# A change to a kernel

A Trainium2 kernel in raw Bass. Each change is traced through the code before it is run; then its result is given, and at the end why.

## The inputs

From the reference program:

~~~python
D_MODEL = 2048
BATCH = 1
SEQ = 256
DEPTH = 1
CHUNK = 64
Q_BLOCK = 128
ROPE_THETA = 10000.0
EPS = 1e-6
DA_HEADS = 8
DA_HEAD_DIM = 128
DA_V_DIM = 2 * DA_HEAD_DIM
DA_QK_WIDTH = DA_HEADS * 2 * DA_HEAD_DIM
DA_WIDTH = DA_HEADS * DA_V_DIM
RW_HEAD_DIM = 64
RW_HEADS = D_MODEL // RW_HEAD_DIM
RW_WIDTH = RW_HEADS * RW_HEAD_DIM
RW_DECAY_RANK = max(32, int(round(math.sqrt(D_MODEL) * 1.8 / 32)) * 32)
RW_AAA_RANK = max(32, int(round(math.sqrt(D_MODEL) * 1.8 / 32)) * 32)
RW_GATE_RANK = max(32, int(round(0.6 * D_MODEL ** 0.8 / 32)) * 32)
RW_GN_EPS = 1e-5 * RW_HEAD_DIM
RW_TOTAL = 3 * RW_WIDTH + RW_DECAY_RANK + RW_AAA_RANK + RW_GATE_RANK
D_FF = -(-8 * D_MODEL // (3 * 256)) * 256
OFF_DA_Q = 0
OFF_DA_K = OFF_DA_Q + DA_QK_WIDTH
OFF_DA_V = OFF_DA_K + DA_QK_WIDTH
OFF_RW = OFF_DA_V + DA_WIDTH
OFF_GATE = OFF_RW + RW_TOTAL
N_IN = OFF_GATE + 2 * D_MODEL
HEAD_DIM = 64
S5_CH = D_MODEL // 4
S5_GROUP = 16
S5_NG = S5_CH // S5_GROUP
S5_P = 64
NSA_KV = 4
def setup_inputs(seed=0):
    out = dict(first_inputs(seed))
    for name, value in second_inputs(seed + 1).items():
        if name != "x":
            out[name + "_2"] = value
    return out
def setup_inputs(seed=0):
    import zlib
    import numpy as np
    out = dict(_drawn_inputs(seed))
    spreads = {}
    factors = {'b_gate': 8.0,
     'rw_w_up': 4.356,
     'rw_k_k': 8.106,
     'rw_ln_b': 8.0,
     's5_lambda_re_2': 64.0,
     's5_lambda_im_2': 64.0,
     's5_log_dt_2': 64.0,
     's5_b_re_2': 64.0,
     's5_b_im_2': 64.0,
     's5_c_re_2': 64.0,
     's5_c_im_2': 64.0,
     's5_b_glu_2': 64.0,
     'nsa_cmp_pos_2': 35.389,
     'rel_bias_2': 6.234,
     'ffn_conv_b_2': 34.545,
     'ln_g_2': 8.275,
     'ln_b_2': 8.452}
    for name, (base, spread) in spreads.items():
        noise = np.random.default_rng([zlib.crc32(name.encode()), seed]).standard_normal(out[name].shape)
        drawn = base * np.exp(spread * noise) if base else spread * noise
        out[name] = __import__('jax').numpy.asarray(drawn.astype(out[name].dtype))
    for name, factor in factors.items():
        out[name] = (out[name] * factor).astype(out[name].dtype)
    return out
~~~

## The kernel

This version passes the check below. Parts that the changes do not touch are left out, as marked.

~~~python
import math
from contextlib import ExitStack
import numpy as np
import concourse.bass as bass
from concourse import mybir
F32 = mybir.dt.float32
ALU = mybir.AluOpType
ACT = mybir.ActivationFunctionType
AX = mybir.AxisListType
P = 128
D = 2048
T = 256
DB = D // P
D_FF = 5632
FB = D_FF // P
# ... lines 16 to 23 left out
EPS = 1e-6
DA_EPS = 1e-5
GN_EPS = 1e-5 * 64
LN_EPS = 1e-5
LAMBDA_INIT = 0.8 - 0.6 * math.exp(-0.3 * 0)
ALPHA = 2.0 ** 0.25
NEG = -1e30
ARENA = 19328
RING = 4
# ... lines 33 to 47 left out
        self.name, self.units, self.slots, self.blocks, self.layout = name, units, slots, blocks, layout
        self.slot, self.bank, self.store = slot, bank, store
def plan():
    slot = bank = store = 0
    out = {}
    for name, units, slots, blocks, layout in STAGES:
# ... lines 54 to 58 left out
PLAN, N_SLOTS, N_STORED = plan()
# ... lines 60 to 83 left out
def constants():
# ... lines 85 to 99 left out
    half = 64
# ... lines 101 to 141 left out
def build(nc, t_in, t_out):
    ctx = ExitStack()
    with ctx:
        def sb(name, shape):
            return ctx.enter_context(nc.sbuf_tensor(name, shape, F32))
# ... lines 147 to 149 left out
        def sem(name):
            if name not in sems:
                sems[name] = ctx.enter_context(nc.semaphore(name))
            return sems[name]
        ring = sb("weight_ring", [P, RING, SLOT])
        xT = sb("xT", [P, DB, T])
        hT = sb("hT", [P, DB, T])
        yT = sb("yT", [P, DB, T])
# ... lines 158 to 161 left out
        small = sb("small", [P, 64])
        psg = [ctx.enter_context(nc.psum_tensor(f"product_bank{i}", [P, 512], F32)) for i in range(4)]
        pm = [ctx.enter_context(nc.psum_tensor(f"mixer_bank{i}", [P, 512], F32)) for i in range(4)]
        def const(name):
            a, b = CONST_AT[name]
            return consts[:, a:b]
        def norm_param(name):
            n = NORMS.index(name)
            return params[:, 16 * n:16 * n + 16]
# ... lines 171 to 180 left out
        units = scratch("units", [N_STORED, P, 512])
# ... lines 182 to 187 left out
        w_ready = [sem(f"weight_slot{s}_ready") for s in range(RING)]
        w_used = sem("weight_slots_used")
        bank_free = [sem(f"product_bank{s}_free") for s in range(4)]
        stored = [sem(f"out_stage{s}_stored") for s in range(RING)]
        def stream_weights(sp):
# ... lines 193 to 195 left out
            with sp.Fori(1, turns) as i:
                for s in range(RING):
                    g = sp.snap(i * RING + s)
                    used = sp.snap(i * RING + (s - RING + 1))
# ... lines 200 to 202 left out
            for g in range(turns * RING, N_SLOTS):
                sp.wait_ge(w_used, g - RING + 1)
                sp.dma_start(ring[:, g % RING, :], weights[g, :, :]).then_inc(w_ready[g % RING], 16)
# ... lines 206 to 208 left out
        def weave(products_, mixer, every):
            for n, _ in enumerate(mixer):
                for _ in range(every(n) if callable(every) else every):
                    next(products_, None)
            run(products_)
# ... lines 214 to 222 stand in the diff
                    return
                for u in range(4 * first):
                    body(0, u)
                with eng.Fori(first, st.units // 4) as i:
                    for j in range(4):
                        body(i, j)
            return over
# ... lines 230 to 238 stand in the diff
            def unit(i, j):
                b = (st.bank + j) % 4
                bank = psg[b]
                wait(pe, bank_free[b], i + (st.bank + j) // 4)
                for n in range(slots):
                    q = st.slot + (j // per_slot) * slots + n
                    s = q % RING
                    if j % per_slot == 0:
                        pe.wait_ge(w_ready[s], 16 * slots * i + 16 * (q // RING + 1))
                    cols = 256 * per_slot
                    w = ring[:, s, 0:st.blocks * cols].rearrange("p (k n) -> p k n", n=cols)
                    w = w[:, :, (j % per_slot) * 256:(j % per_slot) * 256 + 256]
# ... lines 251 to 256 stand in the diff
                                lhs, rhs = src[:, kk, half * P:half * P + P], w[:, k, :]
                            out = bank[:, half * T:half * T + T]
                            first = kk == 0 and (slots == 1 or half == 0)
                            mm = pe.matmul(out, lhs, rhs, start=first, stop=kk == slots * st.blocks - 1,
# ... lines 261 to 267 stand in the diff
                pe.wait_ge(sem(ready), count)
            for u in range(st.units):
                b, s = (st.bank + u) % 4, (st.slot + u) % RING
                wait(pe, bank_free[b], (st.bank + u) // 4)
                pe.wait_ge(w_ready[s], 16 * ((st.slot + u) // RING + 1))
                w = ring[:, s, :].rearrange("p (k n) -> p k n", n=256)
                for half in range(2):
                    for k in range(16):
                        if st.layout == "T":
                            lhs, rhs = w[:, k, half * P:half * P + P], src[:, k, :]
                        else:
                            lhs, rhs = src[:, k, half * P:half * P + P], w[:, k, :]
                        mm = pe.matmul(psg[b][:, half * T:half * T + T], lhs, rhs, start=k == 0, stop=k == 15)
                        if k == 7 or (k == 15 and half == 0):
# ... lines 282 to 284 left out
        def unit_done(eng, st, i, j):
            slots, per_slot = int(max(1, st.slots)), max(1, int(1 / st.slots))
            eng.wait_ge(w_used, i * 4 * slots + st.slot + (j // per_slot + 1) * slots)
        def store_units(act, name):
            st = PLAN[name]
            def unit(i, j):
                b, o = (st.bank + j) % 4, (st.store + j) % RING
                unit_done(act, st, i, j)
                wait(act, stored[o], 16 * i + 16 * ((st.store + j) // RING))
                act.activation(ostage[:, o, :], psg[b][:, :], ACT.Copy).then_inc(bank_free[b], 1)
                act.wait_ge(bank_free[b], i + (st.bank + j) // 4 + 1)
                row = i * 4 + (st.store + j)
                act.dma_start(units[bass.ds(row, 1), :, :].rearrange("o p n -> p (o n)") if not isinstance(row, int)
                              else units[row, :, :], ostage[:, o, :]).then_inc(stored[o], 16)
            groups(act, st)(unit)
        def store_quarters(act, name):
            st = PLAN[name]
            for u in range(st.units):
# ... lines 303 to 307 left out
                wait(act, stored[o], 16 * ((st.store + u) // RING))
                act.activation(ostage[:, o, :], psg[b][:, :], ACT.Copy).then_inc(bank_free[b], 1)
                act.wait_ge(bank_free[b], (st.bank + u) // 4 + 1)
                act.dma_start(units[st.store + u, :, :], ostage[:, o, :]).then_inc(stored[o], 16)
                yield
        def stage_stored(eng, name):
            st = PLAN[name]
            end = st.store + st.units
            for o in range(RING):
                wait(eng, stored[o], 16 * ((end - o + RING - 1) // RING))
        def load_inputs(pool):
            pool.dma_start(xT[:, :, :], t_in["xT"]).then_inc(sem("x_loaded"), 16)
            pool.dma_start(consts[:, :], t_in["consts"]).then_inc(sem("consts_loaded"), 16)
            pool.dma_start(params[:, :], t_in["params"]).then_inc(sem("params_loaded"), 16)
            pool.memset(small[:, 0:1], EPS)
            pool.memset(small[:, 1:2], DA_EPS)
# ... lines 324 to 407 stand in the diff
         rw["kp"], rw["Kt"], rw["rk"], rw["d"], rw["keep1"], rw["L1"]) = carve(
            256, 256, 512, 2 * RW_PW, 2 * 3 * 257, 768, 256, 256, 256,
            256, 256, 256, 256, 256, 256, 256, 256, 256,
# ... lines 411 to 418 left out
        def all_kept(eng):
            for s in range(2):
                eng.wait_ge(sem(f"rw1_keeps{s}"), KEPT * RW_TILES // 2)
# ... lines 422 to 424 left out
        def rw1_pool(pool):
# ... lines 426 to 428 left out
            pool.dma_start(arena[:, 4096:4096 + 512], units[lo, :, :]).then_inc(sem("lora_loaded"), 16)
            pool.dma_start(rw["gl"], units[lo + 1, :, :]).then_inc(sem("lora_loaded"), 16)
# ... lines 431 to 444 left out
        def rw1_dve(dve):
# ... lines 446 to 448 left out
            for n, (buf, mu) in enumerate([(rw["wl"], "mu_wl"), (rw["al"], "mu_al"),
# ... lines 450 to 455 left out
                last = dve.scalar_tensor_tensor(buf, rw["d"], misc(mu), buf, ALU.mult, ALU.add)
            last.then_inc(sem("lora_mixed"), 1)
# ... lines 458 to 529 left out
        def rw1_act(act):
# ... lines 531 to 533 left out
            def keep_tile(i, s):
# ... lines 535 to 541 left out
                for par in range(2):
                    src = rw_L[s][64 * par:64 * par + 64, :].rearrange("p (u t) -> p u t", u=4)
                    act.dma_start(lu[row, par, :, :, :], src).then_inc(stored_, 16)
            def tile(i, s):
# ... lines 546 to 553 left out
                act.activation(rw_keep[s][:, a:z], pm[1][:, 0:256], ACT.Copy).then_inc(sem("rw1_sigmoids"), 1)
                act.wait_ge(sem("rw1_kk_raw"), b1)
                act.activation(rw["sq"], rw["kk"], ACT.Square).then_inc(sem("rw1_kk_sq"), 1)
                yield
                act.wait_ge(sem("rw1_kk_sum"), b1)
                act.activation(rw["nrm"], pm[0][:, 0:256], ACT.Sqrt).then_inc(sem("rw1_norm"), 1)
# ... lines 560 to 562 left out
                act.activation(rw["Pinv"], rw["cum"], ACT.Exp, scale=-1.0).then_inc(sem("rw1_powers"), 1)
# ... lines 564 to 626 left out
        def inv_dve(dve):
            all_kept(dve)
            L = inv_L.rearrange("p (s t) -> p s t", s=C)
            M = inv_M.rearrange("p (c t) -> p c t", c=C)
# ... lines 631 to 635 left out
            for t in range(1, C):
# ... lines 637 to 640 left out
                last = dve.reduce_sum(M[:, 0:t, t:t + 1], tmp, AX.X)
# ... lines 642 to 686 left out
        def rw2_pe(pe):
            def group(n):
                for c in range(NCH):
# ... lines 690 to 697 left out
                    def by_rows(terms):
                        seen = set()
                        for rows in (0, 1):
                            if rows:
                                pe.drain()
                            for r, quadrant, out, lhs, rhs in terms:
                                if r == rows:
                                    last = pe.matmul(out, lhs, rhs, start=quadrant not in seen, stop=True,
# ... lines 706 to 781 left out
        def rw2_dve(dve):
            def group(n):
# ... lines 784 to 799 left out
                for pair in range(GT // 2):
# ... lines 801 to 811 left out
                    for h in range(2):
# ... lines 813 to 820 left out
                        last = dve.tensor_tensor(obT[:, b, :], d, kept_all("g", g), ALU.mult)
# ... lines 822 to 833 left out
        def da_pool(pool):
            stage_stored(pool, "v")
            for h in range(DA_HEADS):
# ... lines 837 to 841 left out
                for c, row in enumerate([PLAN["qk"].store + h, PLAN["qk"].store + 8 + h, PLAN["v"].store + h]):
                    pool.dma_start(dain[:, s, c, :], units[row, :, :]).then_inc(sem(f"da_in{s}"), 16)
        def da_pe(pe):
# ... lines 845 to 847 left out
            pe.matmul(pm[0][:, 0:2], const("ones"), da_st[:, 0:2], start=True, stop=True).then_inc(sem("lam_sum"), 1)
            pe.wait_ge(sem("lam_done"), 1)
            def head(i, s):
# ... lines 851 to 866 left out
                pe.transpose(pm[2][:, 256:384], da_p[:, 128:256], const("identity")).then_inc(sem("attn_turned"), 1)
# ... lines 868 to 884 left out
        def da_dve(dve):
# ... lines 886 to 893 left out
            def head(i, s):
# ... lines 895 to 897 left out
                two = lambda v: v.rearrange("p (m t) -> p m t", m=2)
# ... lines 899 to 909 left out
                S = da_s.rearrange("p (m n) -> p m n", m=2)
# ... lines 911 to 927 left out
                for qb, (a, z) in enumerate([(0, 256), (256, 384)]):
                    last = dve.scalar_tensor_tensor(da_p[:, a:z], S[:, 1, a:z], da_st[:, 12 + qb:13 + qb], da_t[:, a:z],
                                                    ALU.mult, ALU.add)
                last.then_inc(sem("attn_probs"), 1)
# ... lines 932 to 937 left out
                for e in range(2):
                    o = oaT[:, 2 * h + e, :] if isinstance(h, int) else \
                        arena[:, bass.ds(h * 512 + e * 256, 256)]
                    last = dve.scalar_tensor_tensor(o, pm[3][:, e * T:e * T + T], da_st[:, 14 + e:15 + e], da_r,
                                                    ALU.mult, ALU.mult)
                last.then_inc(sem("attn_head_done"), 1)
# ... lines 944 to 946 left out
        def da_act(act):
            act.wait_ge(sem("lam_sum"), 1)
            act.activation(da_st[:, 2:4], pm[0][:, 0:2], ACT.Exp).then_inc(sem("lam_exp"), 1)
            def head(i, s):
# ... lines 951 to 953 left out
                S = da_s.rearrange("p (m n) -> p m n", m=2)
                for qb, (a, z) in enumerate([(0, 256), (256, 384)]):
                    for m in range(2):
                        n = 2 * qb + m
                        act.activation(S[:, m, a:z], S[:, m, a:z], ACT.Exp, scale=float(P) ** -0.5,
                                       bias=da_st[:, 4 + n:5 + n], accum_out=da_st[:, 8 + n:9 + n])
# ... lines 960 to 962 left out
                act.activation(da_pt, pm[2][:, 0:384], ACT.Copy).then_inc(sem("attn_pt"), 1)
                yield
                act.wait_ge(sem("attn_out"), h1)
                act.activation(da_sq, pm[3][:, :], ACT.Square).then_inc(sem("da_sq"), 1)
# ... lines 967 to 974 left out
        mixT = hT[:, :, :]
# ... lines 976 to 982 left out
        def branch_a_act(act):
            st = PLAN["branch_a"]
            act.wait_ge(w_used, PLAN["gates"].slot + 16)
            for u in range(8):
# ... lines 987 to 991 left out
                act.activation(mixT[:, 2 * u:2 * u + 2, :], psg[b][:, :].rearrange("p (h t) -> p h t", h=2), ACT.Copy)\
                    .then_inc(bank_free[b], 1)
                yield
            act.drain().then_inc(sem("branch_a_ready"), 1)
        def gates_dve(dve):
# ... lines 997 to 1007 left out
            for u in range(8):
# ... lines 1009 to 1012 left out
                dve.tensor_tensor(g, psg[b][:, :].rearrange("p (h t) -> p h t", h=2), g, ALU.mult).then_inc(bank_free[b], 1)
                dve.drain()
                dve.tensor_tensor(mix, mix, g, ALU.add)
            dve.drain().then_inc(sem("mix_ready"), 1)
# ... lines 1017 to 1021 left out
        fT = arena[:, 0:FB * T].rearrange("p (b t) -> p b t", b=FB)
        silu = carve(4 * T, at=16384)[0].rearrange("p (s t) -> p s t", s=4)
        def ffn_act(act):
            st = PLAN["ffn_in"]
            def unit(i, j):
                b = (st.bank + j) % 4
                unit_done(act, st, i, j)
                u = 4 * i + j
                if not (isinstance(u, int) and u < 4):
                    act.wait_ge(sem("ffn_mul"), u - 3)
                act.activation(silu[:, j % 4, :], psg[b][:, 0:T], ACT.Silu).then_inc(sem("ffn_silu"), 1)
# ... lines 1033 to 1037 left out
        def ffn_dve(dve):
            st = PLAN["ffn_in"]
            def unit(i, j):
                b = (st.bank + j) % 4
                dve.wait_ge(sem("ffn_silu"), 4 * i + j + 1)
                u = 4 * i + j
                dst = fT[:, u, :] if isinstance(u, int) else arena[:, bass.ds(u * T, T)]
                dve.tensor_tensor(dst, silu[:, j % 4, :], psg[b][:, T:2 * T], ALU.mult)
                dve.drain().then_inc(bank_free[b], 1)
                dve.nop().then_inc(sem("ffn_mul"), 1)
# ... lines 1048 to 1052 left out
            dve.drain().then_inc(sem("ffn_ready"), 1)
        def mem_pool(pool):
            pool.wait_ge(w_used, PLAN["ffn_in"].slot + PLAN["ffn_in"].units)
            pool.dma_start(hT[:, :, :], t_in["memT"]).then_inc(sem("mem_loaded"), 16)
        ST = 16
        (s5_u, s5_Er, s5_Ei, s5_x, s5_q, s5_w, _, s5_more) = carve(1024, 4096, 4096, 2048, 16 * 24, 2048, 4608, 1024)
        s5_t = yT.rearrange("p b t -> p (b t)")
        s5q = s5_q.rearrange("p (n b) -> p n b", b=16)
        s5_BC = [half[:, n:n + 512] for half in (s5_t[:, 2048:3072], s5_more) for n in (0, 512)]
        s5_wglu = s5_w.rearrange("p (k n) -> p k n", k=4)
        uT = s5_u.rearrange("p (b t) -> p b t", b=4)
        s5yT, s5zT = hT[:, 8:12, :], hT[:, 12:16, :]
        Er, Ei = s5_Er.rearrange("p (b t) -> p b t", b=ST), s5_Ei.rearrange("p (b t) -> p b t", b=ST)
        SQ = ["delta", "mag", "th", "k", "r", "rc", "sin", "cos", "ar1", "ai", "den", "cr", "ci", "nci", "a", "b",
              "pr", "pi"]
# ... lines 1068 to 1074 stand in the diff
                pool.dma_start(s5_u[:, 512 * n:512 * n + 512], units[PLAN["u5"].store + n, :, :]).then_inc(sem("s5_u_in"), 16)
            for i in range(ST):
                if i == 7:
                    sb_pool(pool)
                if i >= 4:
# ... lines 1080 to 1086 stand in the diff
            act.activation(q5("sin"), q5("r"), ACT.Sin)
            act.activation(q5("cos"), q5("rc"), ACT.Sin).then_inc(sem("s5_trig"), 1)
        def s5_act(act):
            for n in range(3 * ST + 2):
# ... lines 1091 to 1096 left out
            for n in range(4):
                act.wait_ge(sem("s5_glu_sum"), n + 1)
                act.activation(s5yT[:, n, :], pm[n % 2][:, 0:T], ACT.Sigmoid, bias=misc("s5_b_glu")[:, n:n + 1])\
                    .then_inc(sem("s5_glu"), 1)
            yield
        def s5_dve(dve):
# ... lines 1103 to 1177 left out
            X = [s5_x[:, 256 * n:256 * n + 256] for n in range(8)]
# ... lines 1179 to 1183 left out
            for i in range(ST):
# ... lines 1185 to 1210 left out
                S = s5_t[:, 3072 + 512 * (i % 2):3072 + 512 * (i % 2) + 512]
# ... lines 1212 to 1219 left out
                stt(S[:, T:2 * T], S[:, T:2 * T], -1.0, t2, ALU.mult, ALU.subtract).then_inc(sem("s5_states"), 1)
# ... lines 1221 to 1225 left out
            for n in range(4):
                dve.wait_ge(sem("s5_glu"), n + 1)
                last = tt(hT[:, n, :], s5zT[:, n, :], s5yT[:, n, :], ALU.mult)
            last.then_inc(sem("s5_done"), 1)
            yield
        def s5_pe(pe):
# ... lines 1232 to 1240 left out
            def outputs(i):
# ... lines 1242 to 1245 left out
                S = s5_t[:, 3072 + 512 * (i % 2):3072 + 512 * (i % 2) + 512]
# ... lines 1247 to 1281 left out
        def sb_pool(pool):
            stage_stored(pool, "sv")
            for n in range(4):
                pool.dma_start(sb_in[:, 512 * n:512 * n + 512], units[PLAN["sqk"].store + n, :, :]).then_inc(sem("sb_in"), 16)
            for n in range(2):
                pool.dma_start(sb_v[:, 512 * n:512 * n + 512], units[PLAN["sv"].store + n, :, :]).then_inc(sem("sb_in"), 16)
# ... lines 1288 to 1316 left out
        def sb_act(act):
            def output(h):
                r, b = slice(64 * (h % 2), 64 * (h % 2) + 64), h // 2
                act.wait_ge(sem("attn_out"), SB_AT + h + 1)
                act.activation(hT[r, 4 + b, :], pm[3][r, 0:256], ACT.Copy).then_inc(sem("attn_head_done"), 1)
# ... lines 1322 to 1339 left out
        def sb_dve(dve):
            for h in range(SB_HEADS):
# ... lines 1342 to 1356 left out
                dve.tensor_tensor(sb_w, sb_w, const("past_mask"), ALU.mult).then_inc(sem("attn_probs"), 1)
# ... lines 1358 to 1378 left out
        def nsa_pool(pool):
# ... lines 1380 to 1386 left out
            for j in range(2):
                u = units[PLAN["nkc"].store + j, :, :]
                for par in range(2):
                    src = u[64 * par:64 * par + 64, :].rearrange("p (g t) -> p g t", g=2)
# ... lines 1391 to 1393 left out
                for par in range(2):
                    src = u[64 * par:64 * par + 64, :].rearrange("p (g t) -> p g t", g=2)
# ... lines 1396 to 1411 left out
        def nsa_pe(pe):
# ... lines 1413 to 1438 left out
            for b in range(4):
                done = PLAN["ng"].bank + 1
                pe.wait_ge(bank_free[b], (done - b + 3) // 4)
# ... lines 1442 to 1488 left out
        def nsa_act(act):
# ... lines 1490 to 1493 left out
            for j in range(2):
                act.activation(n_H[:, 60 * j:60 * j + 60], pm[3][:, 64 * j:64 * j + 60], ACT.Gelu_apprx_tanh,
                               bias=n_pos[:, j:j + 1])
# ... lines 1497 to 1516 left out
            for h in range(NH):
# ... lines 1518 to 1528 left out
                act.activation(hT[r, 8 + b, :], bank[0][r, 0:256], ACT.Copy).then_inc(sem("attn_head_done"), 1)
        def nsa_dve(dve):
# ... lines 1531 to 1541 left out
            for h in range(NH):
# ... lines 1543 to 1572 left out
                for w in range(2):
                    for qb, (a, z) in enumerate([(256, 384), (0, 256)]):
                        v = n_s[:, 384 * w + a:384 * w + z]
                        dve.tensor_scalar(v, v, n_st[:, 24 + 2 * w + qb:25 + 2 * w + qb], None, ALU.mult)
                for qb in range(2):
                    v = n_cs[:, 16 * qb:16 * qb + 15]
                    last = dve.tensor_scalar(v, v, n_st[:, 28 + qb:29 + qb], None, ALU.mult)
                last.then_inc(sem("attn_probs"), 1)
        XH = 4
        (x_q, x_k, x_v, x_s, x_pt, x_st) = carve(1024, 1024, 1024, 512, 512, 8)
# ... lines 1583 to 1589 stand in the diff
        def xa_pe(pe):
            pe.wait_ge(sem("xa_in"), 96)
            for h in range(XH):
# ... lines 1593 to 1597 left out
                for kb in range(2):
                    for qb in range(2):
                        mm = pe.transpose(pm[1][:, kb * T + qb * P:kb * T + qb * P + P],
                                          x_s[:, qb * T + kb * P:qb * T + kb * P + P], const("identity"))
# ... lines 1602 to 1609 left out
        def xa_act(act):
            sc = float(P) ** -0.5
            for h in range(XH):
                act.wait_ge(sem("attn_max"), XA_SOFT_AT + h + 1)
                for qb in range(2):
                    act.activation(x_s[:, qb * T:qb * T + T], pm[0][:, qb * T:qb * T + T], ACT.Exp, scale=sc,
                                   bias=x_st[:, 2 + qb:3 + qb], accum_out=x_st[:, 4 + qb:5 + qb])
                act.drain().then_inc(sem("attn_exp"), 1)
                act.wait_ge(sem("attn_turned"), XA_SOFT_AT + h + 1)
                act.activation(x_pt, pm[1][:, :], ACT.Copy).then_inc(sem("attn_pt"), 1)
                act.wait_ge(sem("attn_out"), XA_AT + h + 1)
                act.activation(xoT[:, h, :], pm[2][:, 0:T], ACT.Copy).then_inc(sem("attn_head_done"), 1)
        def xa_dve(dve):
            for h in range(XH):
# ... lines 1624 to 1628 left out
                dve.reciprocal(x_st[:, 4:6], x_st[:, 4:6])
                dve.drain()
                for qb in range(2):
                    v = x_s[:, qb * T:qb * T + T]
                    last = dve.tensor_scalar(v, v, x_st[:, 4 + qb:5 + qb], None, ALU.mult)
                last.then_inc(sem("attn_probs"), 1)
        CV_AT = FB * T
        (cv_p, cv_u, cv_t, cv_g) = carve(352, 4 * 516, 2 * 512, 2 * 256, at=CV_AT)
        cvu = cv_u.rearrange("p (s h t) -> p s h t", s=4, h=2)
# ... lines 1638 to 1644 stand in the diff
            act.wait_ge(sem("conv_zero"), 1)
            def unit(i, j):
                u = 4 * i + j
                b = (st.bank + j) % 4
                unit_done(act, st, i, j)
                if not (isinstance(u, int) and u < 4):
                    act.wait_ge(sem("conv_read"), u - 3)
                act.activation(cvu[:, j % 4, :, 2:258], psg[b][:, :].rearrange("p (h t) -> p h t", h=2), ACT.Copy)\
                    .then_inc(bank_free[b], 1)
                act.wait_ge(sem("conv_done"), u + 1)
                act.activation(cvg[:, j % 2, :], cvt[:, j % 2, 1, :], ACT.Gelu_apprx_tanh).then_inc(sem("conv_gelu"), 1)
            for u in range(4):
                unit(0, u)
            with act.Fori(1, st.units // 4) as i:
                for j in range(4):
# ... lines 1660 to 1666 stand in the diff
                u = 4 * i + j
                b = (st.bank + j) % 4
                dve.wait_ge(bank_free[b], i + (st.bank + j) // 4 + 1)
                col = lambda h, k: cv_p[:, 8 * u + 4 * h + k:8 * u + 4 * h + k + 1] if isinstance(u, int) else \
                    arena[:, bass.ds(u * 8 + (CV_AT + 4 * h + k), 1)]
                U, V = cvu[:, j % 4, :, :], cvt[:, j % 2, :, :]
                for h in range(2):
                    dve.tensor_scalar(V[:, h, :], U[:, h, 2:258], col(h, 2), col(h, 3), ALU.mult, ALU.add)
                dve.drain()
                for h in range(2):
                    dve.scalar_tensor_tensor(V[:, h, :], U[:, h, 1:257], col(h, 1), V[:, h, :], ALU.mult, ALU.add)
                dve.drain()
                for h in range(2):
                    last = dve.scalar_tensor_tensor(V[:, h, :], U[:, h, 0:256], col(h, 0), V[:, h, :], ALU.mult, ALU.add)
                dve.drain().then_inc(sem("conv_done"), 1)
                dve.nop().then_inc(sem("conv_read"), 1)
                dve.wait_ge(sem("conv_gelu"), u + 1)
                dst = fT[:, u, :] if isinstance(u, int) else arena[:, bass.ds(u * T, T)]
                dve.tensor_tensor(dst, V[:, 0, :], cvg[:, j % 2, :], ALU.mult)
                dve.drain()
            for u in range(4):
                unit(0, u)
            with dve.Fori(1, st.units // 4) as i:
                for j in range(4):
                    unit(i, j)
            dve.drain().then_inc(sem("conv_ready"), 1)
        block = ctx.enter_context(nc.Block())
        def beside_rw1(n):
            return 1 + (n % 3 == 0)
        def beside_da(n):
            return 1 + (n % 5 in (1, 3, 4))
        def beside_rw2(n):
            return n % 2
        INV_FIRST = 0.6
        def inverse_steps(n):
            done = lambda m: max(0, round((C - 1) * (INV_FIRST + (1 - INV_FIRST) * m / (5 * DA_HEADS)) ** (1 / 3)))
            return done(n + 1) - done(n)
        SECOND = ("sqk", "sv", "nq", "nkc", "nk", "nv", "ng")
        SB_FROM = 16
        def beside_s5(s5, sb):
            for n, _ in enumerate(s5):
# ... lines 1708 to 1716 left out
        def _(pool):
# ... lines 1718 to 1722 left out
            gates_pool(pool)
            mem_pool(pool)
            s5_pool(pool)
# ... lines 1726 to 1769 stand in the diff
            weave(store_quarters(act, "gates"), da_act(act), beside_da)
# ... lines 1771 to 1801 stand in the diff
                next(inverse)
# ... lines 1803 to 1819 stand in the diff
    s = w.reshape(parts, blocks, P, n // cols, cols).transpose(3, 0, 2, 1, 4)
    s = s.reshape(parts * (n // cols), P, blocks * cols)
    if s.shape[2] < SLOT:
# ... lines 1823 to 1828 left out
def second_parts(i, interleave):
    w = i["w_in_2"][0]
    cols = {"u5": (0, 512), "sqk": (512, 1536), "sv": (1536, 2048), "nq": (2048, 3072), "nkc": (3072, 3584)}
# ... lines 1832 to 1942 left out
~~~

## The check

Each version is built for the chip and then run in the instruction-level simulator with its race detector on. The run must end, and the outputs must be finite and agree with the reference within bounds. A version can fail by a data race, a semaphore race, a deadlock, NaN or inf, wrong values, a read of memory that it has not written, or a refusal by the build. The simulator fills memory that was never written with NaN and refuses most reads of bytes that still belong to an earlier tile.

## Change 1, to the kernel above

~~~diff
--- before.py
+++ after.py
@@ -214,9 +214,9 @@
         def chain(*parts):
             for part in parts:
                 yield from part
-        def groups(eng, st):
+        def groups(eng, st, peel=False):
             def over(body):
-                first = 1 if (st.bank < 4 or st.slot < RING) else 0
+                first = 1 if (st.bank < 4 or st.slot < RING or peel) else 0
                 if st.units % 4 or st.units // 4 - first < 2 or st.slots < 1:
                     for u in range(st.units):
                         body(0, u)
@@ -230,9 +230,9 @@
         def wait(eng, s, value):
             if not isinstance(value, int) or value > 0:
                 eng.wait_ge(s, value)
-        def products(pe, name, src, ready=None, count=1):
+        def products(pe, name, src, ready=None, count=1, chunks=1, after=None):
             st = PLAN[name]
-            if ready:
+            if ready and chunks == 1:
                 pe.wait_ge(sem(ready), count)
             per_slot = max(1, int(1 / st.slots))
             slots = int(max(1, st.slots))
@@ -251,6 +251,8 @@
                     for half in range(2):
                         for k in range(st.blocks):
                             kk = n * st.blocks + k
+                            if chunks > 1 and isinstance(i, int) and i == j == half == 0 and k % (DB // chunks) == 0:
+                                pe.wait_ge(sem(ready), count - chunks + 1 + k // (DB // chunks))
                             if st.layout == "T":
                                 lhs, rhs = w[:, k, half * P:half * P + P], src[:, kk, :]
                             else:
@@ -261,7 +263,9 @@
                                            skip_group_check=slots > 1)
                     if j % per_slot == per_slot - 1:
                         mm.then_inc(w_used, 1)
-            groups(pe, st)(unit)
+                if after:
+                    after(j)
+            groups(pe, st, peel=chunks > 1 or after is not None)(unit)
         def quarters(pe, name, src, ready=None, count=1):
             st = PLAN[name]
             if ready:
@@ -324,84 +328,113 @@
             pool.memset(small[:, 2:3], GN_EPS)
             pool.memset(small[:, 3:4], LN_EPS)
             pool.memset(small[:, 4:5], math.pi / 2).then_inc(sem("small_set"), 1)
-        eps_col = {EPS: 0, DA_EPS: 1, GN_EPS: 2}
+        NCK = 4
+        NB = DB // NCK
+        chunks_of = [slice(NB * c, NB * c + NB) for c in range(NCK)]
         def norm_space():
             sq, r = carve(DB * T, T, at=11264)
             return sq.rearrange("p (b t) -> p b t", b=DB), r
-        def bc_b(v):
-            return v.unsqueeze(1).to_broadcast([P, DB, T])
-        def bc_t(v):
-            return v.unsqueeze(2).to_broadcast([P, DB, T])
-        TURN = {n: k + 1 for k, n in enumerate(["mix_pre", "mix_post", "ffn_pre", "ffn_post", "norm1", "norm2", "norm3"])}
-        def rms_act(act, tag, src, ready=None):
+        def bc_b(v, n=NB):
+            return v.unsqueeze(1).to_broadcast([P, n, T])
+        TURN = {n: k + 1 for k, n in enumerate(["mix_pre", "mix_post", "ffn_pre", "ffn_post", "ln1", "ln2", "ln3"])}
+        SQUARES_AT = {n: NCK * k for k, n in enumerate(["mix_pre", "ffn_pre", "ln1", "ln2", "ln3"])}
+        def squares_act(act, tag, src, ready, count):
             sq, r = norm_space()
-            if ready:
-                act.wait_ge(sem(ready), 1)
-            act.activation(sq, src, ACT.Square).then_inc(sem("norm_squares"), 1)
+            for c, ck in enumerate(chunks_of):
+                act.wait_ge(sem(ready), count - NCK + 1 + c if ready != "x_loaded" else 16)
+                act.activation(sq[:, ck, :], src[:, ck, :], ACT.Square).then_inc(sem("norm_squares"), 1)
+        def root_act(act, tag, bank, eps_col):
+            sq, r = norm_space()
             act.wait_ge(sem("norm_sum"), TURN[tag])
-            act.activation(r, pm[0][:, 0:T], ACT.Sqrt, bias=small[:, 0:1]).then_inc(sem("norm_root"), 1)
-        def rms_pe(pe, tag):
+            act.activation(r, bank[:, 0:T], ACT.Sqrt, bias=small[:, eps_col:eps_col + 1]).then_inc(sem("norm_root"), 1)
+        def squares_pe(pe, tag, bank):
             sq, r = norm_space()
-            pe.wait_ge(sem("norm_squares"), TURN[tag])
             for b in range(DB):
-                mm = pe.matmul(pm[0][:, 0:T], const("ones_mean"), sq[:, b, :], start=b == 0, stop=b == DB - 1)
+                if b % NB == 0:
+                    pe.wait_ge(sem("norm_squares"), SQUARES_AT[tag] + b // NB + 1)
+                mm = pe.matmul(bank[:, 0:T], const("ones_mean"), sq[:, b, :], start=b == 0, stop=b == DB - 1)
             mm.then_inc(sem("norm_sum"), 1)
-        def rms_dve(dve, tag, src, gain, dst, add_to=None, done=None):
+        def unit_sums(pe, name, src, done):
+            st = PLAN[name]
+            def add(u):
+                b = (st.bank + u) % 4
+                pe.wait_ge(bank_free[b], (st.bank + u) // 4 + 1)
+                for n in (2 * u, 2 * u + 1):
+                    mm = pe.matmul(pm[0][:, 0:T], const("ones_mean"), src[:, n, :], start=n == 0, stop=n == DB - 1)
+                return mm
+            def after(u):
+                if u:
+                    add(u - 1)
+                if u == st.units - 1:
+                    add(u).then_inc(sem(done), 1)
+            return after
+        def post_norm_pe(pe, name, src, ready):
+            sq, r = norm_space()
+            products(pe, name, src, ready=ready, after=unit_sums(pe, name, sq, "norm_sum"))
+        def scaled_into_y(act, name, gain):
+            st = PLAN[name]
+            sq, r = norm_space()
+            for u in range(st.units):
+                b = (st.bank + u) % 4
+                unit_done(act, st, 0, u)
+                for h in range(2):
+                    n = 2 * u + h
+                    act.activation(yT[:, n, :], psg[b][:, h * T:h * T + T], ACT.Identity,
+                                   scale=norm_param(gain)[:, n:n + 1])
+                act.activation(sq[:, 2 * u:2 * u + 2, :], psg[b][:, :].rearrange("p (h t) -> p h t", h=2),
+                               ACT.Square).then_inc(bank_free[b], 1)
+        def reciprocal_dve(dve, tag):
             sq, r = norm_space()
             dve.wait_ge(sem("norm_root"), TURN[tag])
             dve.reciprocal(r, r)
             dve.drain()
-            dve.tensor_tensor(dst, src, bc_b(r), ALU.mult)
-            dve.drain()
-            last = dve.tensor_tensor(dst, dst, bc_t(norm_param(gain)), ALU.mult)
-            if add_to is not None:
-                dve.drain()
-                last = dve.tensor_tensor(add_to, add_to, dst, ALU.add)
-            last.then_inc(sem(done), 1)
+            return r
+        def pre_norm_dve(dve, tag, gain, done):
+            r = reciprocal_dve(dve, tag)
+            for ck in chunks_of:
+                for b in range(ck.start, ck.stop):
+                    last = dve.scalar_tensor_tensor(hT[:, b, :], xT[:, b, :], norm_param(gain)[:, b:b + 1], r,
+                                                    ALU.mult, ALU.mult)
+                last.then_inc(sem(done), 1)
+        def post_norm_dve(dve, tag, done):
+            r = reciprocal_dve(dve, tag)
+            dve.tensor_tensor(yT[:, chunks_of[0], :], yT[:, chunks_of[0], :], bc_b(r), ALU.mult)
+            for c, ck in enumerate(chunks_of):
+                if c + 1 < NCK:
+                    nx = chunks_of[c + 1]
+                    dve.tensor_tensor(yT[:, nx, :], yT[:, nx, :], bc_b(r), ALU.mult)
+                dve.drain()
+                dve.tensor_tensor(xT[:, ck, :], xT[:, ck, :], yT[:, ck, :], ALU.add).then_inc(sem(done), 1)
+        def ln_product_pe(pe, name, src, n, **kw):
+            products(pe, name, src, after=unit_sums(pe, name, yT, "ln_mean"), **kw)
+            squares_pe(pe, f"ln{n}", pm[1])
         def ln_act(act, n):
+            squares_act(act, f"ln{n}", yT, "ln_centred", NCK * n)
+            root_act(act, f"ln{n}", pm[1], 3)
+            for c, ck in enumerate(chunks_of):
+                act.wait_ge(sem("ln_scaled"), NCK * (n - 1) + c + 1)
+                for b in range(ck.start, ck.stop):
+                    last = act.activation(xT[:, b, :], yT[:, b, :], ACT.Identity, bias=norm_param(f"ln_b{n - 1}")[:, b:b + 1],
+                                          scale=norm_param(f"ln_g{n - 1}")[:, b:b + 1])
+                last.then_inc(sem("ln_done"), 1)
+        def ln_dve(dve, n, name):
+            st = PLAN[name]
             sq, r = norm_space()
-            act.wait_ge(sem("ln_centred"), n)
-            act.activation(sq, yT[:, :, :], ACT.Square).then_inc(sem("norm_squares"), 1)
-            act.wait_ge(sem("norm_sum"), 4 + n)
-            act.activation(r, pm[1][:, 0:T], ACT.Sqrt, bias=small[:, 3:4]).then_inc(sem("norm_root"), 1)
-        def ln_pe(pe, n):
-            sq, r = norm_space()
-            pe.wait_ge(sem("ln_added"), n)
-            for b in range(DB):
-                mm = pe.matmul(pm[0][:, 0:T], const("ones_mean"), yT[:, b, :], start=b == 0, stop=b == DB - 1)
-            mm.then_inc(sem("ln_mean"), 1)
-            pe.wait_ge(sem("norm_squares"), 4 + n)
-            for b in range(DB):
-                mm = pe.matmul(pm[1][:, 0:T], const("ones_mean"), sq[:, b, :], start=b == 0, stop=b == DB - 1)
-            mm.then_inc(sem("norm_sum"), 1)
-        def ln_dve(dve, n):
-            sq, r = norm_space()
-            dve.wait_ge(sem("y_ready"), 2 + n)
-            dve.scalar_tensor_tensor(yT[:, :, :], xT[:, :, :], ALPHA, yT[:, :, :], ALU.mult, ALU.add)\
-                .then_inc(sem("ln_added"), 1)
+            for u in range(st.units):
+                b = (st.bank + u) % 4
+                two = slice(2 * u, 2 * u + 2)
+                unit_done(dve, st, 0, u)
+                dve.scalar_tensor_tensor(yT[:, two, :], xT[:, two, :], ALPHA,
+                                         psg[b][:, :].rearrange("p (h t) -> p h t", h=2), ALU.mult, ALU.add)\
+                    .then_inc(bank_free[b], 1)
             dve.wait_ge(sem("ln_mean"), n)
             dve.tensor_copy(r, pm[0][:, 0:T])
             dve.drain()
-            dve.tensor_tensor(yT[:, :, :], yT[:, :, :], bc_b(r), ALU.subtract).then_inc(sem("ln_centred"), 1)
-            dve.wait_ge(sem("norm_root"), 4 + n)
-            dve.reciprocal(r, r)
-            dve.drain()
-            dve.tensor_tensor(yT[:, :, :], yT[:, :, :], bc_b(r), ALU.mult)
-            dve.drain()
-            dve.tensor_tensor(yT[:, :, :], yT[:, :, :], bc_t(norm_param(f"ln_g{n - 1}")), ALU.mult)
-            dve.drain()
-            dve.tensor_tensor(xT[:, :, :], yT[:, :, :], bc_t(norm_param(f"ln_b{n - 1}")), ALU.add)\
-                .then_inc(sem("ln_done"), 1)
-        def into_y(act, name):
-            st = PLAN[name]
-            def unit(i, j):
-                b = (st.bank + j) % 4
-                unit_done(act, st, i, j)
-                act.activation(yT[:, 2 * j:2 * j + 2, :], psg[b][:, :].rearrange("p (h t) -> p h t", h=2),
-                               ACT.Copy).then_inc(bank_free[b], 1)
-            for u in range(st.units):
-                unit(0, u)
-            act.drain().then_inc(sem("y_ready"), 1)
+            for ck in chunks_of:
+                dve.tensor_tensor(yT[:, ck, :], yT[:, ck, :], bc_b(r), ALU.subtract).then_inc(sem("ln_centred"), 1)
+            reciprocal_dve(dve, f"ln{n}")
+            for ck in chunks_of:
+                dve.tensor_tensor(yT[:, ck, :], yT[:, ck, :], bc_b(r), ALU.mult).then_inc(sem("ln_scaled"), 1)
         rw = {}
         (rw["wl"], rw["al"], rw["gl"], rw["pack"], rw["p"], rw["x"], rw["sg"], rw["a"], rw["kk"],
          rw["sq"], rw["nrm"], rw["cum"], rw["cumex"], rw["Pex"], rw["Pin"], rw["Pinv"], rw["kka"], rw["Bt"],
@@ -1068,7 +1101,7 @@
         def q5(name):
             return s5q[:, SQ.index(name), :]
         def s5_pool(pool):
-            pool.wait_ge(sem("block1_done"), 1)
+            pool.wait_ge(sem("block1_done"), NCK)
             pool.dma_start(s5_wglu, t_in["w_glu"]).then_inc(sem("s5_glu_in"), 16)
             stage_stored(pool, "u5")
             for n in range(2):
@@ -1080,7 +1113,7 @@
                     pool.wait_ge(sem("s5_tile_read"), i - 3)
                 pool.dma_start(s5_BC[i % 4], t_in["s5_bc"][i, :, :]).then_inc(sem(f"s5_bc_in{i % 4}"), 16)
         def s5_angles_act(act):
-            act.wait_ge(sem("block1_done"), 1)
+            act.wait_ge(sem("block1_done"), NCK)
             act.activation(q5("delta"), misc("log_dt"), ACT.Exp).then_inc(sem("s5_delta"), 1)
             act.wait_ge(sem("s5_th"), 1)
             act.activation(q5("mag"), q5("a"), ACT.Exp)
@@ -1583,7 +1616,7 @@
         xoT = arena[:, 5120:5120 + 1024].rearrange("p (b t) -> p b t", b=XH)
         def xa_pool(pool):
             stage_stored(pool, "xq")
-            pool.wait_ge(sem("ln_done"), 1)
+            pool.wait_ge(sem("ln_done"), NCK)
             for n in range(2):
                 for dst, name in ((x_q, "xq"), (x_k, "mem_k"), (x_v, "mem_v")):
                     pool.dma_start(dst[:, 512 * n:512 * n + 512], units[PLAN[name].store + n, :, :]).then_inc(sem("xa_in"), 16)
@@ -1638,7 +1671,7 @@
         cvt = cv_t.rearrange("p (s h t) -> p s h t", s=2, h=2)
         cvg = cv_g.rearrange("p (s t) -> p s t", s=2)
         def conv_pool(pool):
-            pool.wait_ge(sem("ln_done"), 2)
+            pool.wait_ge(sem("ln_done"), 2 * NCK)
             pool.dma_start(cv_p, t_in["conv"]).then_inc(sem("conv_in"), 16)
         def conv_act(act):
             st = PLAN["up2"]
@@ -1660,7 +1693,7 @@
                     unit(i, j)
         def conv_dve(dve):
             st = PLAN["up2"]
-            dve.wait_ge(sem("ln_done"), 2)
+            dve.wait_ge(sem("ln_done"), 2 * NCK)
             dve.memset(cvu[:, :, :, 0:2], 0.0).then_inc(sem("conv_zero"), 1)
             dve.wait_ge(sem("conv_in"), 16)
             def unit(i, j):
@@ -1726,44 +1759,39 @@
             nsa_pool(pool)
             xa_pool(pool)
             conv_pool(pool)
-            pool.wait_ge(sem("ln_done"), 3)
+            pool.wait_ge(sem("ln_done"), 3 * NCK)
             pool.dma_start(t_out, xT[:, :, :]).then_inc(sem("out_written"), 16)
             pool.wait_ge(sem("out_written"), 16)
         @block.tensor
         def _(pe):
             pe.wait_ge(sem("consts_loaded"), 16)
-            rms_pe(pe, "mix_pre")
-            products(pe, "rkv", hT, ready="mix_in")
+            squares_pe(pe, "mix_pre", pm[0])
+            products(pe, "rkv", hT, ready="mix_in", count=NCK, chunks=NCK)
             products(pe, "lora", hT)
             weave(chain(quarters(pe, "qk", hT), quarters(pe, "v", hT)), rw1_pe(pe), beside_rw1)
             weave(quarters(pe, "gates", hT), da_pe(pe), beside_da)
             weave(quarters(pe, "branch_a", oaT, ready="attn_head_done", count=DA_HEADS), rw2_pe(pe), beside_rw2)
             products(pe, "branch_b", obT, ready="rw2_group_done", count=RW_TILES // GT)
-            products(pe, "out", mixT, ready="mix_ready")
-            rms_pe(pe, "mix_post")
-            rms_pe(pe, "ffn_pre")
-            products(pe, "ffn_in", hT, ready="ffn_in")
-            products(pe, "ffn_out", fT, ready="ffn_ready")
+            post_norm_pe(pe, "out", mixT, "mix_ready")
+            squares_pe(pe, "ffn_pre", pm[0])
+            products(pe, "ffn_in", hT, ready="ffn_in", count=NCK, chunks=NCK)
+            post_norm_pe(pe, "ffn_out", fT, "ffn_ready")
             products(pe, "mem_k", hT, ready="mem_loaded", count=16)
-            rms_pe(pe, "ffn_post")
             products(pe, "mem_v", hT)
-            products(pe, "u5", xT, ready="block1_done")
+            products(pe, "u5", xT, ready="block1_done", count=NCK, chunks=NCK)
             weave(chain(*(quarters(pe, name, xT) for name in SECOND)), beside_s5(s5_pe(pe), sb_pe(pe)), 2)
             nsa_pe(pe)
-            products(pe, "out2", hT)
-            ln_pe(pe, 1)
-            products(pe, "xq", xT, ready="ln_done", count=1)
+            ln_product_pe(pe, "out2", hT, 1)
+            products(pe, "xq", xT, ready="ln_done", count=NCK, chunks=NCK)
             xa_pe(pe)
-            products(pe, "xo", xoT)
-            ln_pe(pe, 2)
-            products(pe, "up2", xT, ready="ln_done", count=2)
-            products(pe, "down2", fT, ready="conv_ready")
-            ln_pe(pe, 3)
+            ln_product_pe(pe, "xo", xoT, 2)
+            products(pe, "up2", xT, ready="ln_done", count=2 * NCK, chunks=NCK)
+            ln_product_pe(pe, "down2", fT, 3, ready="conv_ready")
         @block.scalar
         def _(act):
             act.wait_ge(sem("small_set"), 1)
-            act.wait_ge(sem("x_loaded"), 16)
-            rms_act(act, "mix_pre", xT[:, :, :])
+            squares_act(act, "mix_pre", xT, "x_loaded", 16)
+            root_act(act, "mix_pre", pm[0], 0)
             store_units(act, "rkv")
             store_units(act, "lora")
             weave(chain(store_quarters(act, "qk"), store_quarters(act, "v")), rw1_act(act), beside_rw1)
@@ -1771,31 +1799,30 @@
             inv_act(act)
             weave(branch_a_act(act), rw2_act(act), beside_rw2)
             gates_act(act)
-            into_y(act, "out")
-            rms_act(act, "mix_post", yT[:, :, :])
-            rms_act(act, "ffn_pre", xT[:, :, :], ready="x_mixed")
+            scaled_into_y(act, "out", "g_mix_post")
+            root_act(act, "mix_post", pm[0], 0)
+            squares_act(act, "ffn_pre", xT, "x_mixed", NCK)
+            root_act(act, "ffn_pre", pm[0], 0)
             ffn_act(act)
-            into_y(act, "ffn_out")
-            rms_act(act, "ffn_post", yT[:, :, :])
+            scaled_into_y(act, "ffn_out", "g_ffn_post")
+            root_act(act, "ffn_post", pm[0], 0)
             store_units(act, "mem_k")
             store_units(act, "mem_v")
             s5_angles_act(act)
             store_units(act, "u5")
             weave(chain(*(store_quarters(act, name) for name in SECOND)), beside_s5(s5_act(act), sb_act(act)), 2)
             nsa_act(act)
-            into_y(act, "out2")
             ln_act(act, 1)
             store_units(act, "xq")
             xa_act(act)
-            into_y(act, "xo")
             ln_act(act, 2)
             conv_act(act)
-            into_y(act, "down2")
             ln_act(act, 3)
         @block.vector
         def _(dve):
             dve.wait_ge(sem("params_loaded"), 16)
-            rms_dve(dve, "mix_pre", xT[:, :, :], "g_mix_pre", hT[:, :, :], done="mix_in")
+            dve.wait_ge(sem("x_loaded"), 16)
+            pre_norm_dve(dve, "mix_pre", "g_mix_pre", "mix_in")
             run(rw1_dve(dve))
             inverse, first = inv_dve(dve), round((C - 1) * INV_FIRST ** (1 / 3))
             for _ in range(first):
@@ -1803,17 +1830,17 @@
             weave(inverse, da_dve(dve), inverse_steps)
             run(rw2_dve(dve))
             gates_dve(dve)
-            rms_dve(dve, "mix_post", yT[:, :, :], "g_mix_post", yT[:, :, :], add_to=xT[:, :, :], done="x_mixed")
-            rms_dve(dve, "ffn_pre", xT[:, :, :], "g_ffn_pre", hT[:, :, :], done="ffn_in")
+            post_norm_dve(dve, "mix_post", "x_mixed")
+            pre_norm_dve(dve, "ffn_pre", "g_ffn_pre", "ffn_in")
             ffn_dve(dve)
-            rms_dve(dve, "ffn_post", yT[:, :, :], "g_ffn_post", yT[:, :, :], add_to=xT[:, :, :], done="block1_done")
+            post_norm_dve(dve, "ffn_post", "block1_done")
             run(beside_s5(s5_dve(dve), sb_dve(dve)))
             nsa_dve(dve)
-            ln_dve(dve, 1)
+            ln_dve(dve, 1, "out2")
             xa_dve(dve)
-            ln_dve(dve, 2)
+            ln_dve(dve, 2, "xo")
             conv_dve(dve)
-            ln_dve(dve, 3)
+            ln_dve(dve, 3, "down2")
 def slots_of(w, blocks, cols=256):
     rows, n = w.shape
     parts = rows // (P * blocks)
~~~

### Trace

1. Hunks, in order.
- `groups` takes `peel`, which forces `first = 1`.
- `products` takes `chunks` and `after`. It waits on `ready` in steps inside unit 0, and calls `after(j)` behind each unit.
- The norm helpers are rewritten: `norm_squares`, `norm_sum`, `norm_root`, `ln_mean`, `ln_centred`, new `ln_scaled`, `bank_free`, `pm[0]`, `pm[1]`, `psg`, `sq`/`r` at arena 11264, and `yT`, `xT`, `hT`.
- `block1_done` and `ln_done` now count 4 per norm, and the waits in `s5_pool`, `s5_angles_act`, `xa_pool`, `conv_pool`, `conv_dve` and the output DMA follow.
- The tensor, scalar and vector programs call the new helpers. `into_y`, `y_ready` and `ln_added` are gone.

2. Chunked waits. Do the values fit? With `count=4, chunks=4`, `count - chunks + 1 + k // 4` gives 1, 2, 3, 4 at k = 0, 4, 8, 12. For `up2`, count 8 gives 5 to 8. `pre_norm_dve` increments once per four blocks, behind the fourth block's write. VectorE is strict FIFO, so block b of chunk c is covered. `ln_act` likewise increments `ln_done` once per chunk, giving 4, 8, 12 after norms 1, 2, 3. These match `NCK`, `2 * NCK`, `3 * NCK`. Closed.

3. Peeling. Could a loop body receive a symbolic i where `after(j)` needs the absolute unit? The post-product stages cover D = 2048 columns at 256 per unit, 8 units. `8 // 4 - 1 = 1 < 2`, so all are unrolled as `body(0, u)` and j runs 0 to 7. For `up2`, units 0 to 3 are peeled with i = 0, and only these take chunk waits. Closed.

4. Norm counters. `SQUARES_AT` gives 0, 4, 8, 12, 16 for mix_pre, ffn_pre, ln1, ln2, ln3. `squares_act` adds 4 each time, while `scaled_into_y` adds only to `bank_free`. `norm_sum` gets one each from mix_pre, out, ffn_pre, ffn_out, ln1, ln2, ln3: values 1 to 7, equal to `TURN`. `ln_centred` is awaited at `4n - 3 + c`. `ln_scaled` is awaited at `4(n-1) + c + 1`. All meet their increments.

5. Arena overlap. In `ffn_out`, `sq` is written while PE still reads `fT`. `fT` covers 0 to 44 * 256 = 11264 and `sq` starts at 11264, ending at 15360 with `r` to 15616. `silu` starts at 16384. No overlap.

6. `r` and `pm[0]` reuse. Could the ffn_pre root overwrite `r` while `post_norm_dve` reads it? ScalarE first waits for `x_mixed` 4, whose last increment is behind every multiply with `r`. Could ffn_pre sums overwrite `pm[0]` before the mix_post root is read? PE waits for `norm_squares` 5, issued on ScalarE behind that root. Both close.

7. Arithmetic. `scaled_into_y` writes y*gain, squares the unscaled product, and `post_norm_dve` multiplies by the reciprocal root, then adds into `xT`. That is the old value. The [P, 1] scale pointer is legal on ScalarE by the Trainium skill's ScalarE page. `ln_dve` folds ALPHA*x plus the PSUM product in one instruction with only one PSUM tensor input, which the PSUM page allows.

8. The new dependence in `unit_sums`. PE, behind unit u's matmuls, runs `add(u - 1)`, which does `pe.wait_ge(bank_free[b], (st.bank + u) // 4 + 1)` for unit u-1. That increment comes from an engine that first runs `unit_done(eng, st, 0, u - 1)`. When is that wait met? It asks `w_used` for `st.slot + ((u-1) // per_slot + 1) * slots`.
For `out`, `src` has 16 blocks of 256 columns, a whole slot, so per_slot is 1. Unit 0 increments `w_used`, the reader frees the bank, and `add(0)` behind unit 1 goes through. Middle trip: `add(3)` behind unit 4 needs the fourth release, already given. Last: `add(7)` behind unit 7 needs the eighth, given by unit 7 itself. `out2` is the same.

9. `ffn_out` and `down2`. `fT` has 44 blocks, so several slots make up one unit. The increment stands inside the `n` loop, so each unit gives `slots` increments, and `unit_done` asks `(j + 1) * slots`. A completed unit satisfies its own wait. Closed.

10. `xo`. `xoT` is viewed with `b=XH`, 4 blocks. The product code has a fractional-slot form: `per_slot = max(1, int(1 / st.slots))`, `cols = 256 * per_slot`. `quarters` views a whole slot as 16 blocks of 256, so SLOT is 4096 columns. The STAGES entry of `xo` is left out. Which stage uses the fractional form? It must have `blocks * 256 * per_slot <= 4096`, so at most 8 blocks. The printed model-width sources `hT`, `xT` have 16 and `fT` has 44; only `xoT` visibly has 4. A slot filled with 4 blocks holds 4 * 1024 = 4096 columns, giving per_slot = 4.

11. Run `xo` by hand with per_slot = 4, slots = 1. `if j % per_slot == per_slot - 1: mm.then_inc(w_used, 1)` fires only at j = 3 and j = 7.
- Unit 0: matmuls issued, no `w_used` increment. `after(0)` does nothing, since `if u:` is false.
- Unit 1: matmuls issued, again no increment. `after(1)` calls `add(0)`, and PE waits for `bank_free` of unit 0.
- VectorE in `ln_dve(dve, 2, "xo")` is at `unit_done(dve, st, 0, 0)`: `w_used >= st.slot + (0 // 4 + 1) * 1`. That release is due from unit 3's last matmul, behind the blocked PE wait.
PE waits for VectorE, and VectorE waits for PE. Could an earlier stage supply the count? `w_used` stands at exactly `st.slot` once prior stages are done, so it is one short. Could ScalarE free the bank? It is at `squares_act`, waiting for `ln_centred`. The cycle has no exit.

12. Why the old form ran is checkable: PE wrote units 0 to 3 into the four product banks without waiting for this stage's readers, then released the slot at j = 3. If the hidden value were 1/2, the release at j = 1 would precede `after(1)` and the cycle would vanish. Then each slot would be half empty, so 1/4 is the likelier reading.

13. Remaining places. The `ln_mean` group stays open in `pm[0]` across product matmuls in `psg` banks, and zero regions are per bank, so nothing is cleared. In `ln_dve`, the `pm[0]` read follows the final `ln_mean` increment, and the square sums go to `pm[1]`. The wait that ends `nsa_pe` is left out, so the `pm[0]` hand-over before `out2` rests on unseen lines.

14. Weighing. The steps before `xo` show no race, wrong count or illegal operand. The fault met first is the stop in `xo` at unit 1, certain on every schedule if four units share a slot, as the 4-block source and 4096-column slot indicate. The forecast is a deadlock.

Verdict before the run: it deadlocks (chance of passing: 10 in 100).

### Result

The version deadlocked.

~~~text
DeadlockException: Deadlock detected!
simulate(): machine quiescent with 61 timeline(s) still parked — deadlock:
  core 0 I-10703: parked on SemWait { wait: SyncWait { sync_type: semaphore, id: 238, ant_name: Some("ln_centred"), wait_mode: sem_ge_imm, wait_value: Some(5), wait_reg: None }, receive_overhead_ns: 8 }
  core 0 I-13789: parked on SemWait { wait: SyncWait { sync_type: semaphore, id: 104, ant_name: Some("weight_slots_used"), wait_mode: sem_ge_imm, wait_value: Some(200), wait_reg: None }, receive_overhead_ns: 7 }
[cut]
~~~

## Trying a fix

Steps 10 and 11 found this. The cut message fits: `ln_centred` at 5 is ScalarE in `ln_act(act, 2)`, and `weight_slots_used` at 200 is likely VectorE's first `unit_done` for `xo`. The sums must trail by `per_slot` units; stages of whole slots keep one.

~~~diff
--- before.py
+++ after.py
@@ -357,4 +357,5 @@
         def unit_sums(pe, name, src, done):
             st = PLAN[name]
+            lag = max(1, int(1 / st.slots))
             def add(u):
                 b = (st.bank + u) % 4
@@ -364,8 +365,10 @@
                 return mm
             def after(u):
-                if u:
-                    add(u - 1)
+                if u >= lag:
+                    add(u - lag)
                 if u == st.units - 1:
-                    add(u).then_inc(sem(done), 1)
+                    for v in range(u - lag + 1, u + 1):
+                        mm = add(v)
+                    mm.then_inc(sem(done), 1)
             return after
         def post_norm_pe(pe, name, src, ready):
~~~

With four units to a slot, `add(0)` follows unit 4, behind the release at unit 3; `add(4)` to `add(7)` follow unit 7's release. Unit 4 needs only unit 0's bank, which VectorE can free by then. Sums keep their order and count, with one `ln_mean` increment. Lag 1 repeats the old sequence. The stop may have hidden a fault in the second or third norm, whose arena space the convolution shares, but their printed waits look ordered. Chance of passing: 86 in 100.

The patched version passed the check.

The pass confirms that sums trailing by `per_slot` units end the stop in `xo`, and no second fault showed; the patched version was not run on a chip. The patch cures the fault: PE no longer asks for a bank whose slot it has not released. The last `lag + 1` sums come behind the last product unit: with four units to a slot, `add(3)` to `add(7)`. The word "must" in the try is too strict: a lag of `per_slot - 1` units already puts every `add` behind the release of its slot. The exact number four still rests on the left-out STAGES entry.

## Why change 1 failed

The deciding rule is in the code: PE must not wait for a reader that itself waits for a later PE increment. Before the change PE had no wait on this stage's readers inside the slot; `ln_pe` summed later, after `ln_added`.

A chip would hang too, because the cycle lies in the programmed semaphore waits (not run).

The trace in hindsight. Step 11 decided it, resting on step 10's inference of four units per slot. Step 3 is false in one detail: `i == j == half == 0` gives the chunk waits to unit 0 alone, as step 1 has it, and not to all of units 0 to 3; the forecast does not rest on it. The PE wait is not among the printed lines of the message. The result and the pass of the patch, which alters only stages with several units to a slot, together settle that `xo` shares a slot among units, and by step 12's arithmetic among more than two; `out2` went through, since the parked `ln_centred` wait belongs to the second norm. The exact count of four is not in the message. Step 13's doubt about the end of `nsa_pe` rested on left-out lines; the patched version keeps that hand-over and passes in the simulator.

To carry over. When a producer gains a wait on its consumer's progress inside a product loop, check for each stage that the producer's own release to that consumer, here `w_used` when several units share a slot, comes before that wait in the producer's program.
